# A change to a kernel

A Trainium2 kernel in raw Bass. Each change is traced through the code before it is run; then its result is given, and at the end why.

## The inputs

From the reference program:

~~~python
D_MODEL = 1024
BATCH = 1
SEQ = 256
DEPTH = 1
MEM_LEN = 256
MLA_NOPE = 128
MLA_ROPE = 64
MLA_V = 128
MLA_HEADS = D_MODEL // MLA_V
MLA_KV_RANK = 256
GLA_HEADS = 4
GLA_DK = D_MODEL // 2 // GLA_HEADS
GLA_DV = D_MODEL // GLA_HEADS
GLA_GATE_RANK = 16
GLA_GATE_NORMALIZER = 16.0
GLA_CHUNK = 64
MEM_HEADS = 4
MEM_DQK = 64
MEM_DV = D_MODEL // MEM_HEADS
N_BRANCHES = 3
D_FF = 4 * D_MODEL
ATTN_BLOCK = 128
ROPE_THETA = 10000.0
EPS = 1e-6
IN_SPLITS = (
    MLA_HEADS * (MLA_NOPE + MLA_ROPE),
    MLA_KV_RANK,
    MLA_ROPE,
    GLA_HEADS * GLA_DK,
    GLA_HEADS * GLA_DK,
    GLA_HEADS * GLA_DV,
    GLA_GATE_RANK,
    GLA_HEADS * GLA_DV,
    MEM_HEADS * MEM_DQK,
    N_BRANCHES * D_MODEL,
)
D_IN = sum(IN_SPLITS)
SSM_WIDTH = D_MODEL
SSM_GROUP = 16
SSM_GROUPS = SSM_WIDTH // SSM_GROUP
SSM_STATE = 64
SSM_CHUNK = 128
DT_MIN = 1e-3
DT_MAX = 1e-1
HEAD_DIM = 64
HEADS_PER_GROUP = D_MODEL // 128
DILATED_GROUPS = ((128, 1), (512, 4), (2048, 16))
def setup_inputs(seed=0):
    out = dict(first_inputs(seed))
    for name, value in second_inputs(seed + 1).items():
        if name != "x":
            out[name + "_2"] = value
    return out
def setup_inputs(seed=0):
    import zlib
    import numpy as np
    out = dict(_drawn_inputs(seed))
    spreads = {}
    factors = {'g_mix': 4.056,
     'b_gate': 8.0,
     'g_ckv': 8.0,
     'g_q_nope': 8.0,
     'g_k_nope': 8.0,
     'g_q_rope': 8.0,
     'g_k_rope': 8.0,
     'b_gla_gate': 8.0,
     'g_gla_out': 8.0,
     'g_mem': 8.0,
     'g_q_mem': 8.0,
     'g_k_mem': 8.0,
     'g_ffn': 3.342,
     'norm_w_2': 8.0,
     'lam_re_2': 64.0,
     'lam_im_2': 64.0,
     'log_dt_2': 64.0,
     'b_re_2': 64.0,
     'b_im_2': 64.0,
     'c_re_2': 64.0,
     'c_im_2': 64.0,
     'q_norm_w_2': 8.0,
     'k_norm_w_2': 8.0}
    for name, (base, spread) in spreads.items():
        noise = np.random.default_rng([zlib.crc32(name.encode()), seed]).standard_normal(out[name].shape)
        drawn = base * np.exp(spread * noise) if base else spread * noise
        out[name] = __import__('jax').numpy.asarray(drawn.astype(out[name].dtype))
    for name, factor in factors.items():
        out[name] = (out[name] * factor).astype(out[name].dtype)
    return out
~~~

## The kernel

This version passes the check below. Parts that the changes do not touch are left out, as marked.

~~~python
from contextlib import ExitStack
import concourse.bass as bass
from concourse import mybir
import numpy as np
F32 = mybir.dt.float32
I32 = mybir.dt.int32
ACT = mybir.ActivationFunctionType
ALU = mybir.AluOpType
AX = mybir.AxisListType
P = 128
SEQ = 256
TT = SEQ // P
DM = 1024
KD = DM // P
EPS = 1e-6
# ... lines 16 to 18 left out
GH, GK, GV, GR = 4, 128, 256, 16
# ... lines 20 to 31 left out
ST = SG // 2
# ... lines 33 to 44 left out
RING = 3
# ... lines 46 to 51 left out
ROOT_BITS = float(0x5f3759df)
COLS = {}
for _name, _n in (("g_mix", 8), ("g_mem", 8), ("g_ffn", 8), ("norm_w_2", 8), ("g_ckv", 2), ("g_q_nope", 1),
                  ("g_k_nope", 1), ("b_gla_gate", 4), ("d_skip_2", 8)):
    COLS[_name] = (sum(n for _, n in COLS.values()), _n)
NCOLS = sum(n for _, n in COLS.values())
GAINS = (("g_q_rope", 64), ("g_k_rope", 64), ("g_q_mem", 64), ("g_k_mem", 64), ("g_gla_out", 256),
# ... lines 59 to 67 left out
RG, MV, UP = 3, 4, 5
RS = UP + 4
RA, GLU, SO, WP = RS + 1, RS + 2, RS + 3, RS + 4
NG = WP + 1
def jobs_table():
    def halves(g, c0, w="w_in"):
        return [(f"g{g}{'xy'[i]}", f"g{g}{'ab'[i]}", w, 512 * i, 512, c0, DM) for i in range(2)]
    out = [("ckv", "ckv", "w_in", 0, DM, C_CKV, RANK + ROPE)] + halves(0, C_GQ)
    out += [("ga", "ga", "w_in", 0, DM, C_GA, GR)] + halves(1, C_Q)
# ... lines 77 to 96 left out
    return out + halves(SO, 0, "w_ssm_out_2") + halves(WP, 0, "w_o_2")
JOBS = jobs_table()
JOB = {job[0]: n for n, job in enumerate(JOBS)}
OUTS = list(dict.fromkeys(job[1] for job in JOBS if job[1] != "down"))
GROUPS = [f"g{i}" for i in range(NG)]
ORDERS = {i: (1, 5, 2, 7, 3, 6, 4) for i in range(NG)}
ORDERS[UP] = ORDERS[WP] = (1, 2, 5, 7, 3, 6, 4)
# ... lines 104 to 109 left out
for _job in JOBS:
    _pair = next((x for x in BY_TOKENS if _job[0] in x), None)
# ... lines 112 to 117 left out
    elif _job[0] == _pair[0]:
        HALVES += [(_n, _t) for _t in range(2) for _n in _pair]
# ... lines 120 to 122 left out
STREAMED = [n for n, job in enumerate(JOBS) if job[2]]
GATES = (0, 1, 4, 5, 2, 3)
SEMAPHORES = {
    "x_in0": "first tile of x", "x_in1": "second tile of x", "mem_in": "the memory", "ident_in": "the identity",
    "rows_in": "parameters that become columns", "consts_in": "gains, positions and the gate's weight", "masks_in": "masks and levels",
    "bgate0": "bias of the even gates", "bgate1": "bias of the odd gates", "ssm_in": "state space parameters",
    "weights0": "weights in slot 0", "weights1": "weights in slot 1", "weights2": "weights in slot 2",
    "stored": "tiles of the result in DRAM",
    "half_done": "TensorE: halves of jobs", "taken_act": "ScalarE: outputs out of PSUM", "taken_dve": "outputs out of PSUM",
    "turned_ready": "TensorE: groups of transposes", "turned_taken": "ScalarE: groups of transposes out of PSUM",
    "score_ready": "TensorE: banks of scores, values or states", "score_taken": "those banks out of PSUM",
    "act_step": "ScalarE's own", "dve_step": "VectorE's own", "pool_step": "GpSimd's own",
    "group_product": "TensorE: products of the groups of seven, in order", "group_act": "ScalarE: Q1 and Q5 copied, first block out",
    "group_rows": "sums of a group's rows", "group_sums": "sums of a group's weights: T1, T3, T2, T4",
    "second_out": "blocks made of sums alone", "group_z": "Q5 less Q7 out of PSUM", "first_out": "Q6 and the second block out of PSUM", "last_out": "the third block out of PSUM",
    "one_ready": "the column of ones", "x_ss": "squares of a tile of x", "mem_ss": "squares of a tile of the memory",
    "x_rows": "normalised tiles of x", "mem_rows": "normalised tiles of the memory", "ckv_rows": "tiles of the latent",
    "kpe_rows": "rotated key, twice", "q_rows": "queries without rotation", "qpe_rows": "rotated queries",
    "k_rows": "keys without rotation", "m_rows": "memory attention's queries, then keys",
    "dqk_rows": "one group's queries or keys of the dilated attention",
    "angle": "reduced rotary angles", "rope_ready": "ScalarE: cosines and sines",
    "mla_scores": "heads", "mla_exp": "heads", "mem_scores": "heads", "mem_exp": "heads", "dil_scores": "heads",
    "dil_exp": "heads", "dil_norm": "heads whose probabilities are divided by their sum",
    "gate_ln": "ScalarE: ln(1 + exp(-|x|)) of the forget gates", "silu_sig": "ScalarE: sigmoids of a tile's output gates",
    "silu_done": "a tile's output gates times their sigmoids", "level_diff": "exponents of a level",
    "level_exp": "ScalarE: decays of a level", "level_ready": "decayed queries and keys of a level",
    "amat": "lanes of the products within a tile",
    "gate_in": "a tile of one of the last two gates, biased", "gate_sig": "ScalarE: sigmoids of a gate, or of its tile",
    "y_rows": "a tile's half of the gated sum", "residual": "a tile's half of x with a branch's output added",
    "ff_ready": "ScalarE: blocks of squared rows of the feed-forward", "rows_mixed": "a group's sums of squared rows",
    "weights_mixed": "a group's sums of weights, in two parts", "product": "TensorE: products of the last groups",
    "bexp_ready": "GpSimd: B spread over its group's channels", "dt_ready": "ScalarE: exp(log dt)",
    "theta": "angle and log of the modulus", "trig": "ScalarE: cosine, sine and modulus", "lane_rows": "lane parameters",
    "ab_ready": "halves of the step times B", "mixer_out": "gated linear attention's output, normalised", "c_zero": "GpSimd: C zeroed",
    "c_ready": "quarters of C times f", "ca_ready": "halves of that times the step",
    "m0_ready": "TensorE: B times C, by group", "m0_taken": "that product out of PSUM",
    "u_ready": "state space inputs, even and odd steps stacked", "u2_ready": "halves of those stacks",
    "h_ready": "halves of two tiles of states", "ssm_ready": "TensorE: tiles of state space outputs",
    "ssm_taken": "those tiles out of PSUM", "z_silu": "gates times their sigmoids",
# ... lines 162 to 168 stand in the diff
def taken(name):
    own = {"wo0": ("residual", 3), "wo1": ("residual", 4),
           "gate2": ("gate_in", 3), "gate3": ("gate_in", 4)}
    for i, g in enumerate(GROUPS):
        own[g + "a"], own[g + "b"] = ("first_out", i + 1), ("last_out", i + 1)
    if name in own:
        return own[name]
    by_dve = name in BY_DVE
    return ("taken_dve" if by_dve else "taken_act",
            sum(o not in own and (o in BY_DVE) == by_dve for o in OUTS[:OUTS.index(name) + 1]))
def act_at(i, n):
    return 3 * i + n - max(i - SO, 0)
def product_at(i, q):
    return 7 * i + ORDERS[i].index(q) + 1
def squared_blocks(g):
    return 4 * (g // 2) + (3 if g % 2 else 4)
def build(nc, d, out):
    with ExitStack() as ctx:
        def sb(name, shape, dt=F32):
            return ctx.enter_context(nc.sbuf_tensor(name, shape, dt))
        sems = {name: ctx.enter_context(nc.semaphore(name)) for name in SEMAPHORES}
        def sem(name):
            return sems[name]
        ident = sb("ident", [P, P])
# ... lines 193 to 195 left out
        inv = sb("inv", [P, 40])
        ring = sb("ring", [P, RING, KD * 512])
        hT = sb("hT", [P, KD, SEQ])
        xres = sb("xres", [P, TT, DM])
        st = sb("stats", [P, 400])
        gains = sb("gains", [P, sum(w for _, w in GAINS)])
        rope = sb("rope", [P, 2, TT, 40])
        posi = sb("posi", [P, 2 * TT], I32)
# ... lines 204 to 207 left out
        gain, at = {}, 0
        for name, w in GAINS:
            gain[name] = gains[:, at:at + w]
# ... lines 211 to 235 left out
        ckv = a1(640)
# ... lines 237 to 244 left out
        r_gla = a1(2048); xn1 = r_gla
# ... lines 246 to 248 left out
        wgate = a1(512)
# ... lines 250 to 272 left out
        wmix = [[mixed(1024) for _ in range(3)] for _ in range(2)]
        rmix = [[mixed(256) for _ in range(4)] for _ in range(2)]
        assert mixed.at <= a2.at
        mixed_rows = arena[:, mixed.at - 2048:mixed.at]
        powers = [[a2(ST) for _ in range(2)] for _ in range(7)]
# ... lines 278 to 302 left out
        tail_t2 = {RS: m_tok, RA: sig_glu, GLU: m_tok, SO: arena[:, work_at:work_at + 2048], WP: arena[:, work_at + 4096:work_at + 6144]}
        rows_raw = arena[:, work_at + 6144:work_at + 8192]
        tail_rows = {RS: zs, RA: zs, GLU: rows_raw, SO: arena[:, work_at + 2048:work_at + 4096], WP: rows_raw}
        lam = {}
        for i, name in enumerate(("cos", "sin", "mag", "fre", "fim", "ere", "eim", "sq", "sq2", "are", "aim", "mag2")):
            lam[name] = lane[:, 32 * i:32 * i + 32]
        pair = [ctx.enter_context(nc.psum_tensor(f"pair{i}", [P, 1024], F32)) for i in range(2)]
        bank = {k: [ctx.enter_context(nc.psum_tensor(f"{k}{i}", [P, 512], F32)) for i in range(2)]
                for k in ("turned", "score")}
        m0_bank = bank["score"][0]
        first, second = (pair[OUTS.index(f"g{UP + 3}{x}") % 2] for x in "ab")
        product = {1: bank["turned"][0][:, :], 2: first[:, 0:512], 3: first[:, 512:1024], 4: bank["score"][1][:, :], 5: second[:, 0:512],
                   6: second[:, 512:1024], 7: bank["score"][0][:, :]}
        def quarters(g):
            r = hup[:, 1024 * g:1024 * g + 1024].rearrange("p (k t) -> p k t", t=SEQ)
            slot = STREAMED.index(JOB[f"down{g}"]) % RING
# ... lines 319 to 324 left out
        def group(i):
            a, b = (pair[OUTS.index(f"g{i}{x}") % 2] for x in "ab")
            h = {1: a[:, 0:512], 3: a[:, 512:1024], 2: b[:, 0:512], 4: b[:, 512:1024]}
            w = [ring[:, STREAMED.index(JOB[f"g{i}{x}"]) % RING, :].rearrange("p (k n) -> p k n", n=DM) for x in "xy"]
            b11, b12, b21, b22 = (x[:, :, 512 * n:512 * n + 512] for x in w for n in range(2))
            if i < RS:
                t2, t3 = (x.rearrange("p (k n) -> p k n", n=512) for x in ((sum_t2[i], sum_t3) if i < UP else (up_t2, up_t3)))
                if i in (RG, MV):
                    t3 = b12
                rows = sum_rows[i] if i < UP else up_rows
            else:
                t2, t3 = tail_t2[i].rearrange("p (k n) -> p k n", n=512), b12
                rows = tail_rows[i]
            s1, s3, s2, s4 = (rows[:, 512 * n:512 * n + 512].rearrange("p (k t) -> p k t", t=P) for n in range(4))
            x = {MV: memT, GLU: uT, SO: yssT}[i].rearrange("p (k t) -> p k t", t=SEQ) if i in (MV, GLU, SO) else hT
            a11, a12, a21, a22 = (x[:, k:k + 4, P * t:P * t + P] for t in range(2) for k in (0, 4))
            return h, (a11, a12, a21, a22), (b11, b12, b21, b22), (s1, s2, s3, s4), (t2, t3)
# ... lines 342 to 349 left out
            return [x3[:, t, 512 * n:512 * n + 512] for t in range(TT) for n in range(2)]
        def by_channels(x):
            x3 = x.rearrange("p (c t) -> p c t", t=SEQ)
            return [x3[:, 4 * n:4 * n + 4, P * t:P * t + P] for t in range(TT) for n in range(2)]
        def quarter_of_hidden(i, n):
            t, g = n // 2, 2 * (i - UP) + n % 2
            return hup[:, 1024 * g:1024 * g + 1024].rearrange("p (k t) -> p k t", t=SEQ)[:, :, P * t:P * t + P]
        block = ctx.enter_context(nc.Block())
        @block.sync
        def _(sp):
            def rows_of(names):
# ... lines 361 to 372 stand in the diff
                if n >= RING:
                    before = JOBS[STREAMED[n - RING]][0]
                    if before[:-1] in GROUPS:
                        sp.wait_ge(sem("group_product"), product_at(GROUPS.index(before[:-1]), 7 if before[-1] == "x" else 4))
                    else:
                        sp.wait_ge(sem("half_done"), done(before, 1))
# ... lines 379 to 389 stand in the diff
            def link(ins):
# ... lines 391 to 406 stand in the diff
                if n >= 2:
                    pool.wait_ge(sem("taken_dve"), taken(f"gate{GATES[n - 2]}")[1])
                pool.dma_start(bgate[:, 512 * (n % 2):512 * (n % 2) + 512],
                               d["b_gate"][:, 512 * i:512 * i + 512].to_broadcast([P, 512])).then_inc(sem(f"bgate{n % 2}"), 16)
            pool.wait_ge(sem("score_taken"), SCORES)
            bx = bexp.rearrange("p (i j s c) -> p i j s c", i=2, j=ST, s=2)
            for i, name in enumerate(("b_re_2", "b_im_2")):
                pool.dma_start(bnat[:, 512 * i:512 * i + 512].rearrange("p (j c) -> p j c", c=SP_),
                               d[name][0].rearrange("(j a) n c -> (a n) j c", a=2)).then_inc(sem("ssm_in"), 16)
            for i, name in enumerate(("c_re_2", "c_im_2")):
                for half in range(2):
                    pool.dma_start(cnat[:, 1024 * i:1024 * i + 1024].rearrange("p (j h n) -> p j h n", h=2, n=SN)[:, :, half, :],
# ... lines 419 to 432 left out
        def _(act):
            n_turn, count, squared = [0], [0], {}
            def link(ins):
                count[0] += 1
                ins.then_inc(sem("act_step"), 1)
                act.wait_ge(sem("act_step"), count[0])
            def arrived(name, half=1):
                act.wait_ge(sem("half_done"), done(LAST_JOB[name], half))
# ... lines 441 to 446 left out
            def turned(dst, n, scale=None, rows=P):
# ... lines 448 to 450 left out
                src = bank["turned"][i % 2][0:rows, 0:n]
                if scale is None:
                    act.activation(dst, src, ACT.Copy).then_inc(sem("turned_taken"), 1)
                else:
                    w = n // len(scale)
                    for k, s in enumerate(scale):
                        ins = act.activation(dst[:, w * k:w * k + w], src[:, w * k:w * k + w], ACT.Copy, scale=s)
                    ins.then_inc(sem("turned_taken"), 1)
            act.dma_start(ident[:, :], d["c_ident"]).then_inc(sem("ident_in"), 16)
# ... lines 460 to 462 left out
            def row_norm(t, src, lo, name, sink):
                act.activation(sink, src, ACT.Square, accum_out=st[:, 280 + lo // 2 + t:281 + lo // 2 + t]).then_inc(sem(name + "_ss"), 1)
                squared[name] = squared.get(name, 0) + 1
                act.wait_ge(sem(name + "_ss"), squared[name])
            def turned_rows(t, dst, gain_name=None, blocks=(0, 1)):
                for g in blocks:
# ... lines 469 to 471 left out
                    src = bank["turned"][i % 2][:, :].rearrange("p (k n) -> p k n", n=P)
                    if gain_name is None:
                        ins = act.activation(dst[:, 4 * g:4 * g + 4, P * t:P * t + P], src, ACT.Copy)
                    else:
                        for k in range(4):
                            ins = act.activation(dst[:, 4 * g + k, P * t:P * t + P], src[:, k, :], ACT.Copy,
# ... lines 478 to 480 left out
            def group_copy(i, q):
                act.wait_ge(sem("group_product"), product_at(i, q))
# ... lines 483 to 486 left out
                act.activation(temporaries(i)[q == 5], group(i)[0][1 if q == 1 else 3], ACT.Copy).then_inc(sem("group_act"), 1)
            def group_first(i, dst, scale=1.0):
                act.wait_ge(sem("group_product"), product_at(i, 2))
                src = group(i)[0][1]
                if len(dst.shape) == 3:
                    src = src.rearrange("p (c t) -> p c t", t=P)
                act.activation(dst, src, ACT.Relu if UP <= i < RS else ACT.Copy, scale=scale).then_inc(sem("group_act"), 1)
# ... lines 494 to 529 left out
            act.activation(aT[0:GR, :], p[0:GR, 0:SEQ], ACT.Copy).then_inc(sem("taken_act"), 1)
# ... lines 531 to 563 left out
            def exps(tag, n, parts):
                act.wait_ge(sem(tag + "_scores"), n + 1)
                for k, (a, w, t) in enumerate(parts):
                    s = (soft if tag != "dil" else dsoft)
                    half = (512 if tag != "dil" else 1152) * (n % 2)
# ... lines 569 to 599 left out
            def gate_sigmoid(n, half=None):
                g = gate_buf[:, 1024 * (n % 2):1024 * (n % 2) + 1024]
                if half is not None:
                    act.wait_ge(sem("gate_in"), 2 * half + n - 3)
# ... lines 604 to 742 left out
        def _(dve):
            count, n_score, own = [0], [0], {}
            def link(ins):
                count[0] += 1
                ins.then_inc(sem("dve_step"), 1)
                dve.wait_ge(sem("dve_step"), count[0])
            def step(ins):
                count[0] += 1
                ins.then_inc(sem("dve_step"), 1)
            def mark(ins, name):
                own[name] = own.get(name, 0) + 1
                ins.then_inc(sem(name), 1)
                dve.wait_ge(sem(name), own[name])
            def arrived(name, half=1):
                dve.wait_ge(sem("half_done"), done(LAST_JOB[name], half))
                return pair[OUTS.index(name) % 2]
            def scored():
# ... lines 760 to 762 left out
                return bank["score"][i % 2]
            def tt(o, a, b, op):
                return dve.tensor_tensor(o, a, b, op)
            def bc(x, shape):
                return x.to_broadcast(shape)
            def inverse_root(lo, n):
                v, y, a = st[:, lo:lo + n], st[:, lo + n:lo + 2 * n], st[:, 300:300 + n]
                link(dve.tensor_scalar(y.bitcast(I32), v.bitcast(I32), -0.5, ROOT_BITS, ALU.mult, ALU.add))
                for _step in range(3):
# ... lines 772 to 774 left out
            def mean(dst, src, n):
                link(dve.tensor_scalar(dst, src, 1.0 / n, EPS, ALU.mult, ALU.add))
            def row_norm(t, src, dst, lo, name):
                own[name + "_s"] = own.get(name + "_s", 0) + 1
                dve.wait_ge(sem(name + "_ss"), own[name + "_s"])
                a = lo + 2 * t
                mean(st[:, a:a + 1], st[:, 280 + lo // 2 + t:281 + lo // 2 + t], DM)
                inverse_root(a, 1)
                mark(dve.tensor_scalar(dst, src, st[:, a + 1:a + 2], None, ALU.mult), name + "_rows")
# ... lines 784 to 792 left out
            def group_rows(i):
                _, (a11, a12, a21, a22), _, (s1, s2, s3, s4), _ = group(i)
                mark(tt(s1, a21, a22, ALU.subtract), "group_rows")
                mark(tt(s3, a11, a21, ALU.subtract), "group_rows")
                link(tt(s2, s3, a22, ALU.add))
                mark(tt(s4, a12, s2, ALU.subtract), "group_rows")
            def weights_in(name):
                n = STREAMED.index(JOB[name])
                dve.wait_ge(sem(f"weights{n % RING}"), 16 * (n // RING + 1))
            def group_t1(i):
                _, _, (b11, b12, _, _), _, (t2, _) = group(i)
                weights_in(f"g{i}x")
                if i and i != RA:
                    dve.wait_ge(sem("group_product"), product_at(i - 1 if i != GLU else RS, 6))
                mark(tt(t2, b11, b12, ALU.add), "group_sums")
            def group_t3(i):
                _, _, (_, b12, _, b22), _, (_, t3) = group(i)
                weights_in(f"g{i}y")
                if 0 < i < RS:
                    dve.wait_ge(sem("group_product"), product_at(i - 1, 7))
                mark(tt(t3, b12, b22, ALU.add), "group_sums")
            def group_t2(i):
                _, _, (_, _, _, b22), _, (t2, _) = group(i)
                dve.wait_ge(sem("group_product"), product_at(i, 5))
                mark(tt(t2, t2, b22, ALU.add), "group_sums")
            def group_z(i):
                _, q5, z, _ = temporaries(i)
                dve.wait_ge(sem("group_product"), product_at(i, 7))
                dve.wait_ge(sem("group_act"), act_at(i, 2))
                mark(tt(z, q5, group(i)[0][4], ALU.subtract), "group_z")
            def group_t4(i):
                _, _, (_, _, b21, b22), _, (t2, _) = group(i)
                weights_in(f"g{i}y")
                dve.wait_ge(sem("group_product"), product_at(i, 2))
                mark(tt(b21, t2, b21, ALU.add), "group_sums")
            def blocks(x, dst):
                return x.rearrange("p (c t) -> p c t", t=P) if len(dst.shape) == 3 else x
            def group_v(i):
                q1, _, _, v = temporaries(i)
                dve.wait_ge(sem("group_product"), product_at(i, 6))
                dve.wait_ge(sem("group_act"), act_at(i, 2))
                link(tt(v, group(i)[0][2], q1, ALU.subtract))
            def group_c12(i, c12):
                dve.wait_ge(sem("group_product"), product_at(i, 3))
                dve.wait_ge(sem("group_act"), act_at(i, 3))
                mark(tt(c12, blocks(group(i)[0][3], c12), blocks(temporaries(i)[3], c12), ALU.add), "first_out")
            def group_c22(i, c22):
                _, _, z, v = temporaries(i)
                mark(tt(c22, blocks(z, c22), blocks(v, c22), ALU.add), "second_out")
            def group_middle(i, c12, c22):
                group_v(i)
                group_c12(i, c12)
                group_c22(i, c22)
            def group_last(i, c21):
# ... lines 847 to 854 stand in the diff
            for t in range(TT):
                row_norm(t, mem_tok[:, DM * t:DM * t + DM], mem_tok[:, DM * t:DM * t + DM], 4, "mem")
            group_t3(0)
            group_t2(0)
            dve.wait_ge(sem("consts_in"), 16 * (6 + len(GAINS)))
            link(dve.tensor_copy(posf[:, :], posi[:, :]))
            ang, turns = rope[:, 1, :, :], rope[:, 0, :, :]
            for t in range(TT):
                link(dve.tensor_scalar(ang[:, t, 0:32], inv[:, 0:32], posf[:, t:t + 1], None, ALU.mult))
                link(dve.tensor_scalar(ang[:, t, 32:40], inv[:, 32:40], posf[:, TT + t:TT + t + 1], None, ALU.mult))
            mark(reduce_angle(ang, turns, P), "angle")
            group_z(0)
# ... lines 867 to 873 left out
            dve.wait_ge(sem("taken_act"), taken("ckv")[1])
            ck = ckv.rearrange("p (t c) -> p t c", c=RANK + ROPE)
# ... lines 876 to 886 left out
            link(tt(kr, kr, bc(gain["g_k_rope"].unsqueeze(1), [P, TT, ROPE]), ALU.mult))
# ... lines 888 to 892 left out
            step(tt(tmp[0], x1, cos_a, ALU.mult))
            step(tt(tmp[1], x2, sin_a, ALU.mult))
            step(tt(tmp[2], x1, sin_a, ALU.mult))
# ... lines 896 to 902 left out
            group_z(1)
# ... lines 904 to 935 left out
            link(tt(q16[:, :, NOPE:QW], q16[:, :, NOPE:QW], bc(gain["g_q_rope"].unsqueeze(1), [P, 16, ROPE]), ALU.mult))
# ... lines 937 to 942 left out
            step(tt(tmp[0], x1, cosb, ALU.mult))
            step(tt(tmp[1], x2, sinb, ALU.mult))
            step(tt(tmp[2], x1, sinb, ALU.mult))
# ... lines 946 to 1080 left out
            for i in range(9):
# ... lines 1082 to 1098 left out
                elif i == 2:
                    src = p[:, 0:256].rearrange("p (b n) -> p b n", n=32)
                    link(dve.tensor_copy(am3[0:32, :, 32:64], src[0:32]))
                    taken_score(dve.tensor_copy(am3[64:96, :, 96:128], src[64:96]))
                else:
                    k = i - 3 if i else 5
                    mask = bc(lv3[:, k:k + 1, :], [P, 8, 32])
                    src = p[:, 0:256].rearrange("p (b n) -> p b n", n=32)
# ... lines 1107 to 1242 left out
            def mix(g):
# ... lines 1244 to 1252 left out
                dve.wait_ge(sem(f"weights{n % RING}"), 16 * (n // RING + 1))
# ... lines 1254 to 1290 left out
            every, low, high = slice(0, ST), slice(0, ST // 2), slice(ST // 2, ST)
# ... lines 1292 to 1450 left out
            for s in range(DH // 2 + 1):
                if s == 2:
                    group_c12(RA, ra4[1])
                if s < DH // 2:
                    for src, at, w, mask, a in ((0, 384, 512, masks[:, 1:3, :].rearrange("p g s -> p (g s)"), 132),
# ... lines 1456 to 1468 left out
                    for h in (2 * s, 2 * s + 1):
# ... lines 1470 to 1472 left out
                        step(dve.tensor_scalar(buf[:, 0:384], buf[:, 0:384], st[:, c + 10:c + 11], None, ALU.mult))
# ... lines 1474 to 1480 left out
                if s == 1:
                    group_z(RA)
# ... lines 1483 to 1488 left out
                if s == 3:
                    group_t2(GLU)
                    group_z(GLU)
# ... lines 1492 to 1495 left out
            for n, k in enumerate((0, 1, 3, 2)):
# ... lines 1497 to 1503 left out
            x4 = [xres[:, t, 512 * i:512 * i + 512] for t in range(TT) for i in range(2)]
# ... lines 1505 to 1512 left out
            def gated(dst, src, r, name=None):
                ins = tt(dst, src, r, ALU.mult)
                mark(ins, name) if name else link(ins)
            h, (_, _, z, v) = group(SO)[0], temporaries(SO)
            group_t3(SO)
            dve.wait_ge(sem("gates_ready"), 2)
            dve.wait_ge(sem("group_product"), product_at(SO, 2))
            w = asig[:, 0:512]
            gated(w, h[1], rs4[0])
            mark(tt(m4[0], m4[0], w, ALU.add), "m_sum")
            group_t2(SO)
            group_t4(SO)
            group_z(SO)
            dve.wait_ge(sem("group_product"), product_at(SO, 3))
            gated(w, h[3], rs4[1], "first_out")
            link(tt(m4[1], m4[1], w, ALU.add))
            gated(w, z, rs4[3], "second_out")
            link(tt(m4[3], m4[3], w, ALU.add))
            group_v(SO)
            for k, name in ((1, "m_sum"), (3, "m_sum"), (2, None)):
                gated(w, v, rs4[k])
                ins = tt(m4[k], m4[k], w, ALU.add if name else ALU.subtract)
                mark(ins, name) if name else link(ins)
            dve.wait_ge(sem("group_product"), product_at(SO, 4))
            gated(w, h[4], rs4[2], "last_out")
            mark(tt(m4[2], m4[2], w, ALU.add), "m_sum")
            group_t1(WP)
            h, (_, _, z, v) = group(WP)[0], temporaries(WP)
            dve.wait_ge(sem("turned_taken"), T_M)
            group_rows(WP)
            group_t3(WP)
            dve.wait_ge(sem("group_product"), product_at(WP, 2))
            mark(tt(x4[0], h[1], x4[0], ALU.add), "result")
# ... lines 1546 to 1551 stand in the diff
            group_v(WP)
# ... lines 1553 to 1560 stand in the diff
            turned_at = {}
            def unit(kind):
                n = n_unit[kind]
                n_unit[kind] += 1
                if n >= 2:
                    pe.wait_ge(sem(kind + "_taken"), n - 1)
                return bank[kind][n % 2]
            def turn(name, blocks):
                b = unit("turned")
                a = 0
                for x in blocks:
                    rows = x.shape[0]
                    ins = pe.transpose(b[0:x.shape[1], a:a + rows], x, ident[0:rows, 0:rows])
# ... lines 1574 to 1576 left out
            def is_turned(name):
                pe.wait_ge(sem("turned_taken"), turned_at[name])
            def matmuls(name, half):
                j = JOB[name]
                _, o, w, r0, rows, c0, cols = JOBS[j]
                p = pair[OUTS.index(o) % 2]
                if w is None:
                    return [(p[:, SEQ * h:SEQ * h + SEQ], wgate[0:GR, P * h:P * h + P], aT[0:GR, :], True, True)
                            for h in (2 * half, 2 * half + 1)]
                nk = rows // P
                ws = ring[:, STREAMED.index(j) % RING, 0:nk * cols].rearrange("p (k n) -> p k n", n=cols)
# ... lines 1588 to 1595 left out
                if o in SPLIT_TOKENS:
                    return [(p[:, SEQ * c + P * half:SEQ * c + P * half + P], ws[:, k, P * c:P * c + P],
                             act_(k)[:, P * half:P * half + P], k == 0, k == nk - 1) for c in range(4) for k in range(nk)]
                if cols < P:
                    return [(p[0:cols, 0:SEQ], ws[:, k, :], act_(k), k == 0, k == nk - 1)
                            for k in range(nk // 2 * half, nk // 2 * (half + 1))]
                if o in CHANNEL_MAJOR:
                    return [(p[:, SEQ * c:SEQ * c + SEQ], ws[:, k, P * c:P * c + P], act_(k), k == 0, k == nk - 1)
                            for c in (2 * half, 2 * half + 1) for k in range(nk)]
                return [(p[:, 512 * half:512 * half + cols], act_(k)[:, P * half:P * half + P], ws[:, k, :], k == 0, k == nk - 1) for k in range(nk)]
            finished = [0]
            def half_job(name, half, sub=0, of=1):
                j = JOB[name]
                o = JOBS[j][1]
                if half == 0 and sub == 0:
                    if JOBS[j][2]:
                        n = STREAMED.index(j)
                        pe.wait_ge(sem(f"weights{n % RING}"), 16 * (n // RING + 1))
                    i = OUTS.index(o)
                    if i >= 2 and FIRST_JOB[o] == name:
                        by, v = taken(OUTS[i - 2])
                        pe.wait_ge(sem(by), v)
                mm = matmuls(name, half)
                n = len(mm)
                lo, hi = n * sub // of, n * (sub + 1) // of
                for o_, s, m, a, b in mm[lo:hi]:
                    ins = pe.matmul(o_, s, m, start=a, stop=b)
                if sub == of - 1:
                    assert HALVES[finished[0]] == (name, half), (HALVES[finished[0]], name, half)
                    finished[0] += 1
                    ins.then_inc(sem("half_done"), 1)
            def part(name, q):
                half_job(name, q // 2, q % 2, 2)
            def job(name):
                half_job(name, 0)
                half_job(name, 1)
# ... lines 1632 to 1635 left out
            def turn_rows(name, x, t, blocks=(0, 1)):
                for g in blocks:
                    turn(name, [x[:, DM * t + P * k:DM * t + P * k + P] for k in range(4 * g, 4 * g + 4)])
# ... lines 1639 to 1641 left out
            def group_multiply(i, q, channels=False, sub=0, of=1):
                h, (a11, a12, a21, a22), (b11, b12, b21, b22), (s1, s2, s3, s4), (t2, t3) = group(i)
                a, b = OUTS.index(f"g{i}a"), OUTS.index(f"g{i}b")
                def came(name):
                    n = STREAMED.index(JOB[name])
                    pe.wait_ge(sem(f"weights{n % RING}"), 16 * (n // RING + 1))
                def summed(n):
                    pe.wait_ge(sem("group_sums"), 4 * i + n)
# ... lines 1650 to 1654 left out
                bank_, rows, weights = {1: (1, a11, b11), 5: (3, s1, t2), 2: (1, a12, b21), 7: (4, s3, t3), 3: (3, s4, b22),
                                        6: (2, s2, t2), 4: (4, a22, b21)}[q]
# ... lines 1657 to 1678 left out
                else:
                    summed(4)
                    pe.wait_ge(sem("group_z"), i + 1)
                onto = q in (2, 3, 4)
                if channels:
                    for c in range(4 * sub // of, 4 * (sub + 1) // of):
                        for k in range(4):
                            ins = pe.matmul(h[bank_][:, P * c:P * c + P], weights[:, k, P * c:P * c + P], rows[:, k, :],
                                            start=not onto and c == 0 and k == 0, stop=k == 3, skip_group_check=True)
                else:
                    for k in range(4 * sub // of, 4 * (sub + 1) // of):
                        ins = pe.matmul(h[bank_], rows[:, k, :], weights[:, k, :], start=not onto and k == 0, stop=k == 3,
                                        skip_group_check=True)
# ... lines 1692 to 1705 stand in the diff
            group_multiply(0, 5, True)
            pe.wait_ge(sem("mem_rows"), 1)
            turn_rows("mem", mem_tok, 0)
            group_multiply(0, 2, True)
            pe.wait_ge(sem("mem_rows"), 2)
            turn_rows("mem", mem_tok, 1)
            for q in (7, 3, 6, 4):
                group_multiply(0, q, True)
            job("ga")
            group_multiply(1, 1)
            group_multiply(1, 5)
            pe.wait_ge(sem("ckv_rows"), 2)
            ck = ckv.rearrange("p (t c) -> p t c", c=RANK + ROPE)
            turn("ckv", [ck[:, t, P * k:P * k + P] for k in range(2) for t in range(TT)])
# ... lines 1720 to 1724 left out
            pe.wait_ge(sem("consts_in"), 16 * (6 + len(GAINS)))
            job("gg")
            job("q2")
            is_turned("ckv")
# ... lines 1729 to 1753 left out
            is_turned("kn")
            for h in range(MH + 2):
# ... lines 1756 to 1765 left out
                if h < MH:
                    b = unit("score")
                    r = slice(64 * (h % 2), 64 * (h % 2) + 64)
# ... lines 1769 to 1778 left out
                if h >= 2:
                    i = h - 2
                    is_turned(f"mla{i}")
                    b = unit("score")
# ... lines 1783 to 1793 left out
            is_turned("km")
            vm3 = vm.rearrange("p (t c) -> p t c", c=DM)
            vg3 = vg.rearrange("p (t c) -> p t c", c=DM)
            for i in range(9):
# ... lines 1798 to 1801 left out
                if i < EH:
                    b = unit("score")
# ... lines 1804 to 1874 left out
            pe.wait_ge(sem("x_rows"), 3)
# ... lines 1876 to 1882 left out
            pe.wait_ge(sem("x_rows"), 4)
# ... lines 1884 to 1925 left out
            for g in range(6):
                n = STREAMED.index(JOB[f"down{g}"])
                pe.wait_ge(sem("ff_ready"), squared_blocks(g))
                pe.wait_ge(sem(f"weights{n % RING}"), 16 * (n // RING + 1))
# ... lines 1930 to 1947 left out
            pe.wait_ge(sem(f"weights{n % RING}"), 16 * (n // RING + 1))
# ... lines 1949 to 1957 left out
            pe.wait_ge(sem(f"weights{n % RING}"), 16 * (n // RING + 1))
# ... lines 1959 to 1965 left out
            pe.wait_ge(sem("x_rows"), 5)
# ... lines 1967 to 1970 left out
            pe.wait_ge(sem("x_rows"), 6)
# ... lines 1972 to 2030 left out
            for n, name in enumerate(("dq2", "dk0", "dk1", "dk2")):
# ... lines 2032 to 2040 left out
            is_turned("dqk5")
# ... lines 2042 to 2051 left out
            def pair_scores(products):
                two = [unit("score") for _ in range(2)]
                for n, (cols, g, t, w) in enumerate(products):
                    for e, b in enumerate(two):
                        r = slice(64 * e, 64 * e + 64)
# ... lines 2057 to 2060 left out
            def dil_values(pair_):
                b = unit("score")
# ... lines 2063 to 2070 left out
            for s in range(DH // 2 + 1):
                if s < DH // 2:
                    pair_scores([(slice(256 * g, 256 * g + 256), g, 1, 256) for g in range(2)])
                    eighth()
                    pair_scores([(slice(0, 256), 2, 1, 256)])
                    eighth()
                    pair_scores([(slice(P * g, P * g + P), g, 0, P) for g in range(NDIL)])
                eighth()
                if s:
                    is_turned(f"dil{2 * s - 1}")
# ... lines 2081 to 2091 left out
            pe.wait_ge(sem("score_taken"), n_unit["score"])
# ... lines 2093 to 2097 left out
            pe.wait_ge(sem("m_sum"), 1)
            turn_rows("m", m_tok, 0, (0,))
            for q in (6, 4):
                group_multiply(SO, q)
            pe.wait_ge(sem("m_sum"), 2)
            turn_rows("m first", m_tok, 0, (1,))
            is_turned("m")
            group_multiply(WP, 1)
            for n, g in enumerate((1, 0)):
                pe.wait_ge(sem("m_sum"), 3 + n)
                turn_rows("m", m_tok, 1, (g,))
            assert n_unit["turned"] == T_M, n_unit
# ... lines 2110 to 2117 stand in the diff
        "c_re_2", "c_im_2", "d_skip_2", "w_glu_2", "q_norm_w_2", "k_norm_w_2", "w_ssm_out_2", "w_attn_out_2", "w_o_2"]
def constants():
    p, k = np.arange(P)[:, None], np.arange(SEQ)[None, :]
    back = P + p - k
    masks = [np.where(back >= 0, 0.0, NEG)]
    for window, dil in ((128, 1), (512, 4), (2048, 16)):
        masks.append(np.where((back >= 0) & (back <= window) & (back % dil == 0), 0.0, NEG))
    j, i = np.arange(P)[:, None] % 32, np.arange(32)[None, :]
    levels = [((j // (2 * s) == i // (2 * s)) & (j % (2 * s) < s) & (i % (2 * s) >= s)) for s in LEVELS if s < 32]
    levels.append(i == j)
    one = np.float32(1)
    inv1 = one / (np.float32(10000.0) ** (np.arange(0, ROPE, 2, dtype=np.float32) / np.float32(ROPE)))
    inv2 = np.float32(500000.0) ** (-np.arange(0, RD, 2, dtype=np.float32) / np.float32(RD))
    inv = np.concatenate([inv1, inv2]).astype(np.float32)
    return {
# ... lines 2133 to 2135 left out
        "c_inv": np.ascontiguousarray(np.broadcast_to(inv, (P, inv.size))),
    }
def kernel(**inputs):
# ... lines 2139 to 2148 left out
    for name, a in arrays.items():
        aps[name[3:]] = nc.dram_tensor(name, a.shape, _mybir.dt.from_np(a.dtype), kind="ExternalInput").ap()
# ... lines 2151 to 2154 left out
~~~

## The check

Each version is built for the chip and then run in the instruction-level simulator with its race detector on. The run must end, and the outputs must be finite and agree with the reference within bounds. A version can fail by a data race, a semaphore race, a deadlock, NaN or inf, wrong values, a read of memory that it has not written, or a refusal by the build. The simulator fills memory that was never written with NaN and refuses most reads of bytes that still belong to an earlier tile.

## Change 1, to the kernel above

~~~diff
--- before.py
+++ after.py
@@ -162,7 +162,7 @@
     "gelu_z": "argument of the gelu's sigmoid", "gelu_sig": "ScalarE: that sigmoid", "gelu_ready": "halves of the gelu",
     "gates_ready": "ScalarE: sigmoids of both gates, attention's first", "glu_sig": "ScalarE: sigmoids of the glu's blocks",
     "yss": "blocks of the gated state space output",
-    "m_sum": "a tile's half of the gated sum", "result": "a tile's half of the result",
+    "m_sum": "a tile's half of the gated sum", "last_right": "right half of Q7 of the last group out of PSUM", "result": "a tile's half of the result",
 }
 def done(name, half):
     return HALVES.index((name, half)) + 1
@@ -361,12 +361,26 @@
                 for name in names:
                     a, n = COLS[name]
                     sp.dma_start(prow[a:a + n, :], d[name].rearrange("o (a b) -> (o a) b", b=P)).then_inc(sem("rows_in"), 16)
+            def constants_of_rows():
+                sp.dma_start(inv[:, :], d["c_inv"]).then_inc(sem("consts_in"), 16)
+                for i, name in enumerate(("positions", "positions_2")):
+                    for t in range(TT):
+                        sp.dma_start(posi[:, TT * i + t:TT * i + t + 1],
+                                     d[name][:, P * t:P * t + P].rearrange("o (p a) -> (o p) a", a=1)).then_inc(sem("consts_in"), 16)
+                sp.dma_start(wgate[0:GR, :], d["w_gla_gate"][0]).then_inc(sem("consts_in"), 16)
+                for name, w in GAINS:
+                    src = d[name].rearrange("o a b -> o (a b)") if len(d[name].shape) == 3 else d[name]
+                    sp.dma_start(gain[name], src.to_broadcast([P, w])).then_inc(sem("consts_in"), 16)
             sp.dma_start(xres[:, 0, :], d["x"][0, 0:P, :]).then_inc(sem("x_in0"), 16)
             sp.dma_start(xres[:, 1, :], d["x"][0, P:2 * P, :]).then_inc(sem("x_in1"), 16)
             rows_of(list(COLS)[4:])
             for n, j in enumerate(STREAMED):
                 name, _, w, r0, rows, c0, cols = JOBS[j]
                 slot = n % RING
+                if n == 1:
+                    sp.wait_ge(sem("x_in1"), 16)
+                if n == RING:
+                    constants_of_rows()
                 if n == 2:
                     sp.dma_start(mem_tok.rearrange("p (t c) -> p t c", c=DM),
                                  d["mem"][0].rearrange("(t p) c -> p t c", p=P)).then_inc(sem("mem_in"), 16)
@@ -379,11 +393,10 @@
                 dst = ring[:, slot, 0:rows // P * cols].rearrange("p (k n) -> p k n", n=cols)
                 src = d[w][0, r0:r0 + rows, c0:c0 + cols].rearrange("(k p) n -> p k n", p=P)
                 sp.dma_start(dst, src).then_inc(sem(f"weights{slot}"), 16)
-            for n, (t, i) in enumerate(((0, 0), (0, 1), (1, 1), (1, 0))):
+            for n, (t, c, w) in enumerate(((0, 0, 512), (0, 512, 512), (1, 512, 512), (1, 0, 256), (1, 256, 256))):
                 sp.wait_ge(sem("result"), n + 1)
-                sp.dma_start(out[0, P * t:P * t + P, 512 * i:512 * i + 512],
-                             xres[:, t, 512 * i:512 * i + 512]).then_inc(sem("stored"), 16)
-            sp.wait_ge(sem("stored"), 64)
+                sp.dma_start(out[0, P * t:P * t + P, c:c + w], xres[:, t, c:c + w]).then_inc(sem("stored"), 16)
+            sp.wait_ge(sem("stored"), 80)
         @block.gpsimd
         def _(pool):
             count = [0]
@@ -391,16 +404,7 @@
                 count[0] += 1
                 ins.then_inc(sem("pool_step"), 1)
                 pool.wait_ge(sem("pool_step"), count[0])
-            pool.wait_ge(sem("weights0"), 16)
-            pool.dma_start(inv[:, :], d["c_inv"]).then_inc(sem("consts_in"), 16)
-            for i, name in enumerate(("positions", "positions_2")):
-                for t in range(TT):
-                    pool.dma_start(posi[:, TT * i + t:TT * i + t + 1],
-                                   d[name][:, P * t:P * t + P].rearrange("o (p a) -> (o p) a", a=1)).then_inc(sem("consts_in"), 16)
-            pool.dma_start(wgate[0:GR, :], d["w_gla_gate"][0]).then_inc(sem("consts_in"), 16)
-            for name, w in GAINS:
-                src = d[name].rearrange("o a b -> o (a b)") if len(d[name].shape) == 3 else d[name]
-                pool.dma_start(gain[name], src.to_broadcast([P, w])).then_inc(sem("consts_in"), 16)
+            pool.wait_ge(sem("weights2"), 16)
             pool.dma_start(masks[:, :, :], d["c_masks"]).then_inc(sem("masks_in"), 16)
             pool.dma_start(levels.rearrange("p (l n) -> p l n", n=32), d["c_levels"]).then_inc(sem("masks_in"), 16)
             for n, i in enumerate(GATES):
@@ -847,8 +851,27 @@
                 dve.wait_ge(sem("group_product"), product_at(i, 4))
                 mark(tt(c21, blocks(group(i)[0][4], c21), blocks(temporaries(i)[3], c21), ALU.subtract), "last_out")
             mark(dve.memset(st[:, 399:400], 1.0), "one_ready")
-            for t in range(TT):
-                row_norm(t, xres[:, t, :], xn1[:, DM * t:DM * t + DM], 0, "x")
+            def root_steps(a, scratch):
+                v, y, w = st[:, a:a + 1], st[:, a + 1:a + 2], st[:, scratch:scratch + 1]
+                yield dve.tensor_scalar(v, st[:, 280 + a // 2:281 + a // 2], 1.0 / DM, EPS, ALU.mult, ALU.add)
+                yield dve.tensor_scalar(y.bitcast(I32), v.bitcast(I32), -0.5, ROOT_BITS, ALU.mult, ALU.add)
+                for _step in range(3):
+                    yield tt(w, y, y, ALU.mult)
+                    yield dve.scalar_tensor_tensor(w, w, -0.5, v, ALU.mult, ALU.mult)
+                    yield dve.scalar_tensor_tensor(y, w, 1.5, y, ALU.add, ALU.mult)
+            roots = [root_steps(0, 300), root_steps(2, 302)]
+            dve.wait_ge(sem("x_ss"), 1)
+            for _step in range(6):
+                link(next(roots[0]))
+            dve.wait_ge(sem("x_ss"), 2)
+            for _step in range(5):
+                step(next(roots[0]))
+                link(next(roots[1]))
+            own["x_s"] = 2
+            mark(dve.tensor_scalar(xn1[:, 0:DM], xres[:, 0, :], st[:, 1:2], None, ALU.mult), "x_rows")
+            for _step in range(6):
+                link(next(roots[1]))
+            mark(dve.tensor_scalar(xn1[:, DM:2 * DM], xres[:, 1, :], st[:, 3:4], None, ALU.mult), "x_rows")
             dve.wait_ge(sem("turned_taken"), 5)
             group_rows(0)
             group_t1(0)
@@ -1546,6 +1569,7 @@
             group_t2(WP)
             group_t4(WP)
             group_z(WP)
+            mark(tt(x4[2][:, 256:512], x4[2][:, 256:512], h[4][:, 256:512], ALU.add), "last_right")
             link(tt(x4[3], x4[3], z, ALU.add))
             dve.wait_ge(sem("group_product"), product_at(WP, 3))
             link(tt(x4[1], h[3], x4[1], ALU.add))
@@ -1553,8 +1577,10 @@
             link(tt(x4[2], x4[2], v, ALU.subtract))
             mark(tt(x4[1], x4[1], v, ALU.add), "result")
             mark(tt(x4[3], x4[3], v, ALU.add), "result")
-            dve.wait_ge(sem("group_product"), product_at(WP, 4))
-            mark(tt(x4[2], h[4], x4[2], ALU.add), "result")
+            for n, p in enumerate((h[4], h[1])):
+                dve.wait_ge(sem("group_product"), product_at(WP, 4) + n)
+                right = slice(256 * n, 256 * n + 256)
+                mark(tt(x4[2][:, right], p[:, right], x4[2][:, right], ALU.add), "result")
         @block.tensor
         def _(pe):
             n_unit = {"turned": 0, "score": 0}
@@ -1692,14 +1718,21 @@
                 if sub == of - 1:
                     ins.then_inc(sem("group_product"), 1)
             pe.wait_ge(sem("ident_in"), 16)
+            for _n in range(10):
+                pe.matmul(bank["score"][0][:, 0:P], ident[:, :], ident[:, :], start=True, stop=True)
             pe.wait_ge(sem("rows_in"), 16 * len(COLS))
             turn("cols", [prow[:, :]])
+            for _n in range(3):
+                pe.matmul(bank["score"][0][:, 0:P], ident[:, :], ident[:, :], start=True, stop=True)
             pe.wait_ge(sem("x_rows"), 1)
-            turn_rows("x first", xn1, 0)
+            turn_rows("x low", xn1, 0, (0,))
+            turn_rows("x first", xn1, 0, (1,))
+            is_turned("x low")
+            half_job("ckv", 0, 0, 2)
             pe.wait_ge(sem("x_rows"), 2)
             turn_rows("x", xn1, 1)
             is_turned("x first")
-            half_job("ckv", 0)
+            half_job("ckv", 0, 1, 2)
             is_turned("x")
             half_job("ckv", 1)
             group_multiply(0, 1, True)
@@ -2110,8 +2143,17 @@
             is_turned("m first")
             group_multiply(WP, 2)
             is_turned("m")
-            for q in (5, 7, 3, 6, 4):
+            for q in (5, 7, 3, 6):
                 group_multiply(WP, q)
+            h, (_, _, _, a22), (_, _, b21, _), _, _ = group(WP)
+            pe.wait_ge(sem("group_sums"), 4 * WP + 4)
+            pe.wait_ge(sem("last_right"), 1)
+            pe.wait_ge(sem("result"), 1)
+            for n, p in enumerate((h[4], h[1])):
+                for k in range(4):
+                    ins = pe.matmul(p[:, 256 * n:256 * n + 256], a22[:, k, :], b21[:, k, 256 * n:256 * n + 256],
+                                    start=n == 1 and k == 0, stop=k == 3, skip_group_check=True)
+                ins.then_inc(sem("group_product"), 1)
 _INS = ["x", "mem", "positions", "g_mix", "w_in", "b_gate", "g_ckv", "w_ukv", "g_q_nope", "g_k_nope", "g_q_rope",
         "g_k_rope", "w_gla_gate", "b_gla_gate", "g_gla_out", "g_mem", "w_mem_kv", "g_q_mem", "g_k_mem", "w_o", "g_ffn",
         "w_up", "w_down", "positions_2", "norm_w_2", "w_in_2", "lam_re_2", "lam_im_2", "log_dt_2", "b_re_2", "b_im_2",
~~~

### Trace

1. The hunks in order.
 - `SEMAPHORES`: adds `last_right`.
 - SP: constants (`inv`, `posi`, `wgate`, `gain`; semaphore `consts_in`) move into `constants_of_rows()`, issued at `n == RING`. A wait on `x_in1` is added at `n == 1`. There are five stores, and `stored` ends at 80.
 - GpSimd: loses those DMAs, and its first wait changes from `weights0` to `weights2`.
 - VectorE start: the two norms of x are interleaved through `root_steps`, using `st` columns 0-3, 280, 281, 300, 302.
 - VectorE end: `last_right` on `x4[2]` and `h[4]`, and two halves of the final block.
 - TensorE start: 10 + 3 matmuls into `bank["score"][0]`, a split transposition "x low"/"x first", and half 0 of `ckv` in two parts.
 - TensorE end: Q4 of WP in two column halves, into `h[4]` and `h[1]`.

2. Does `consts_in` still reach its waited value? One DMA for `inv`, four for positions, one for `wgate`, one per gain: 6 + len(GAINS), each 16. Both printed waits use `16 * (6 + len(GAINS))`, the full total, so no subset of increments can meet them. The call stands before `if n >= RING`, so it follows the issue of weights 0, 1, 2 and precedes any wait on a product. No cycle arises there.

3. Do the moved writes meet an earlier owner of the bytes? `gains`, `posi` and `inv` are tensors of their own. `wgate` is an arena piece; its DMA was previously held only by `weights0`, so nothing computed earlier ordered it, and readers wait for `consts_in`. Now it is issued after the wait on `x_in1`. The arena's layout is partly left out; no printed line uses `wgate` earlier.

4. GpSimd waits `weights2 >= 16`, which the DMA at n = 2 supplies without depending on GpSimd. The next DMA to that slot, n = 5, first waits for a product of TensorE, which itself needs the first 16. The masks and levels follow as before.

5. Do the generators yield enough steps and the right order? Each has 2 + 3×3 = 11. `roots[0]`: 6 linked, then 5 in the loop, total 11. `roots[1]`: 5 in the loop, then 6, total 11. In a loop trip, `step` raises the count without a wait and `link` waits for the count that includes it, so both are complete before the next trip. After the fifth trip `st[:,1:2]` is complete before the scaling reads it. The Trainium skill warns that the pipeline flush on VectorE does not make a same-engine read-after-write safe; the waits inside `link` supply the order.

6. Columns: ScalarE writes `280 + lo // 2 + t`, so 280 and 281 with lo = 0. `root_steps(0)` reads 280 and `root_steps(2)` reads 281. v and y are columns 0, 1 and 2, 3, as `a = lo + 2 * t` gave. Scratch 300 and 302 differ, and later uses of 300 onward follow linked instructions. `own["x_s"] = 2` keeps the next `row_norm` waiting for 3. The arithmetic is y = y(1.5 − 0.5·v·y²), the usual step.

7. Can the new wait deadlock? `x_rows` 1 now needs `x_ss` 2, where before it needed 1. If ScalarE took the transposes of tile 0 before squaring tile 1, ScalarE would wait for TensorE, TensorE for `x_rows`, VectorE for ScalarE. ScalarE's call order lies in lines left out (495-529), so this cannot be settled. What is printed gives `row_norm` and `turned_rows` as separate functions, and the squares need only x. This remains a residual risk, not a finding.

8. Warm-up matmuls: `ident_in` is waited for, so `ident` is written. All 13 target columns 0:128 of score bank 0 on one engine; the Trainium skill's PSUM page says matmuls start and complete in program order. No reader touches score bank 0 until a `score_ready`, and `unit("score")` gives that bank to TensorE again at n = 0. The three after `turn("cols")` use a bank other than the one ScalarE reads. They do not call `unit`, so `n_unit` and the `T_M` assertion are unaffected.

9. The split transposition: cols is unit 0, "x low" unit 1, "x first" unit 2 (waits taken ≥ 1), "x" units 3 and 4. The count is five as before, agreeing with VectorE's wait for 5. `turned_rows` signals per block, so "x low" waits for 2 and `hT[:, 0:4, 0:128]` is then written.

10. `half_job("ckv", 0, 0, 2)`: `cols` is 320, so token-major products, nk = 8; sub 0 takes k = 0..3, exactly the low blocks, after waiting for slot 0's weights. Sub 1 takes k = 4..7 after "x first". Does the accumulation survive the transposes between? They write the `turned` banks, whereas the sum lies in `pair[0]`, so no zero region is shared. `HALVES` advances only at sub 1, leaving the order unchanged.

11. The tail. `group_z(WP)` waits for product 7, so `h[4]` holds Q7. Then `x4[2][:, 256:512] += h[4][:, 256:512]`, marked. TensorE meanwhile runs q3 and q6 into `h[3]` and `h[2]`, other 2 KiB banks. It waits for `last_right` before writing `h[4]`, hence also after `group_z`, which was marked earlier on VectorE. The fourth sum, `4 * WP + 4`, is explicit, and `b21` and `a22` were ready for q2 and for "m".

12. Is overwriting `h[1]` safe? It held Q1 + Q2. ScalarE's copy of Q1 must precede q2 already. VectorE's read for `x4[0]` signals `result` 1, which TensorE awaits. n = 1 starts with `start` at k = 0, clearing that whole bank's bits, but no open sum remains there. For n = 0 there is no `start`, and the bits on `h[4]` columns 0:256 are set by Q7, so Q4 adds.

13. While TensorE writes `h[1]`, VectorE reads `h[4]` after product 7·WP + 7: separate banks. VectorE reads the right half after 7·WP + 8, and no later group raises that count. Circularity? `result` 1 and `last_right` need only products 2 and 7 and ScalarE's copies, all before q4.

14. Values: the left half is x − v + (Q7 + Q4). The right half is x + Q7 − v + Q4. They agree with the former whole block. `link` on the subtraction precedes both.

15. Stores: `result` 1 → `x4[0]`, 2 → (0, 512), 3 → (1, 512), 4 → (1, 0:256), 5 → (1, 256:512). `x4[2]` is t = 1, i = 0, which fits. Storing the left half while VectorE writes the right half touches disjoint columns. 5 × 16 = 80.

16. Weighing: no printed line fails. The riskiest new access is the restart of bank `h[1]`, closed by `pe.wait_ge(sem("result"), 1)`. One thing unseen is ScalarE's opening order from step 7, where a hang would come first. The forecast is that the version passes.

Verdict before the run: it passes the check (chance of passing: 88 in 100).

### Result

The version passed the check. It also gave the right result on a Trainium2 chip.

## Why change 1 passed

A near version failed with a data race:

~~~text
PsumBankConflict: PSUM bank conflict (core 0): DVE READ(pair1) and the earlier PE WRITE(pair1) both use PSUM bank 3, partitions 0-31, and nothing orders them: the earlier instruction is PE instruction #2689 and engine DVE is only synchronized with PE instructions through #2685.
Prior Instruction I-6953 :  PE Matmult out=[dt.float32@pair1_set+768:[[1024, 128], [1, 256]]] in=[dt.float32@ring_set+11520:[[12288, 128], [1, 256]], dt.float32@hT_set+1920:[[2048, 128], [1, 128]]] start_tensor_calc=False stop_tensor_calc=True tile_size=(128, 128) tile_position=(0, 0)  update:S[group_product]++1
[cut]
~~~

From that version to this one (the hunks that bear on the fault; one other is left out):

~~~diff
--- before.py
+++ after.py
@@ -1570,4 +1570,5 @@
             group_t4(WP)
             group_z(WP)
+            mark(tt(x4[2][:, 256:512], x4[2][:, 256:512], h[4][:, 256:512], ALU.add), "last_right")
             link(tt(x4[3], x4[3], z, ALU.add))
             dve.wait_ge(sem("group_product"), product_at(WP, 3))
@@ -1577,7 +1578,8 @@
             mark(tt(x4[1], x4[1], v, ALU.add), "result")
             mark(tt(x4[3], x4[3], v, ALU.add), "result")
-            for n in range(2):
+            for n, p in enumerate((h[4], h[1])):
                 dve.wait_ge(sem("group_product"), product_at(WP, 4) + n)
-                mark(tt(x4[2][:, 256 * n:256 * n + 256], h[4][:, 256 * n:256 * n + 256], x4[2][:, 256 * n:256 * n + 256], ALU.add), "result")
+                right = slice(256 * n, 256 * n + 256)
+                mark(tt(x4[2][:, right], p[:, right], x4[2][:, right], ALU.add), "result")
         @block.tensor
         def _(pe):
@@ -2146,9 +2148,10 @@
             h, (_, _, _, a22), (_, _, b21, _), _, _ = group(WP)
             pe.wait_ge(sem("group_sums"), 4 * WP + 4)
-            pe.wait_ge(sem("group_z"), WP + 1)
-            for n in range(2):
+            pe.wait_ge(sem("last_right"), 1)
+            pe.wait_ge(sem("result"), 1)
+            for n, p in enumerate((h[4], h[1])):
                 for k in range(4):
-                    ins = pe.matmul(h[4][:, 256 * n:256 * n + 256], a22[:, k, :], b21[:, k, 256 * n:256 * n + 256],
-                                    start=False, stop=k == 3, skip_group_check=True)
+                    ins = pe.matmul(p[:, 256 * n:256 * n + 256], a22[:, k, :], b21[:, k, 256 * n:256 * n + 256],
+                                    start=n == 1 and k == 0, stop=k == 3, skip_group_check=True)
                 ins.then_inc(sem("group_product"), 1)
 _INS = ["x", "mem", "positions", "g_mix", "w_in", "b_gate", "g_ckv", "w_ukv", "g_q_nope", "g_k_nope", "g_q_rope",
~~~

The delicate place is the last block, whose Q4 is now multiplied in two column halves so that VectorE can take the left half early. The rule, from the Trainium skill's PSUM page, is that TensorE writing and VectorE reading one bank and quadrant at once collide, whatever the columns.

In the near version both halves went into `h[4]`. After the first half's increment VectorE read columns 0:256 of it while TensorE wrote 256:512. The message fits: the write is at `pair1_set+768`, columns 768 to 1023 of `pair1`, in bank 3. VectorE is synchronized with PE instructions through #2685 and the last of the second half's four matmuls is #2689.

The version that passes sends the second half to `p = h[1]`, in another pair tensor, through `enumerate((h[4], h[1]))`, with `start=n == 1 and k == 0`. Two things make that sound. Q7's right half in `h[4]` would be lost to the sum, so the line marked `last_right` adds it to `x4[2]` first, and TensorE waits for it. `h[1]` still held what VectorE adds to `x4[0]`; `pe.wait_ge(sem("result"), 1)` waits for that read.

The trace in hindsight. The forecast was right. Step 13 decided it: the left half is read from `h[4]` while the right half is written to `h[1]`, "separate banks". Steps 11, 12 and 14 close what that move needs: Q7's right half taken out first, `h[1]` read first, and the same sum.

Step 7's doubt about ScalarE's opening order is settled by the pass as far as the simulator goes, and the chip's right result agrees. Steps 9, 10 and 12 rested partly on left-out lines: what `turned_at` holds, how `act_` and the layout sets are defined, and that "ScalarE's copy of Q1 must precede q2 already".

To carry over. When a PSUM result is split so that one engine reads the first part while TensorE still writes the second, check that the two parts lie in different banks, or at least in different quadrants. If the second part goes to a reused bank, check that its old contents were read and the partial sum left behind is added elsewhere.
